# A change to a kernel

A Trainium2 kernel in raw Bass. Each change is traced through the code before it is run; then its result is given, and at the end why.

## The inputs

From the reference program:

~~~python
D_MODEL = 1024
BATCH = 1
SEQ = 512
DEPTH = 2
ATTN_HEADS = 8
HEAD_DIM = 64
ATTN_WIDTH = ATTN_HEADS * HEAD_DIM
DILATED_PATTERNS = ((128, 1), (512, 4), (2048, 16))
REL_BUCKETS = 32
REL_MAX_DISTANCE = 1024
SSD_HEADS = 16
SSD_HEADDIM = 64
SSD_INNER = SSD_HEADS * SSD_HEADDIM
SSD_GROUPS = 2
SSD_STATE = 128
SSD_XBC = SSD_INNER + 2 * SSD_GROUPS * SSD_STATE
SSD_CONV = 7
SSD_CHUNK = 128
SC_WIDTH = 512
SC_CONV = 3
MIX_WIDTH = ATTN_WIDTH + SSD_INNER + SC_WIDTH
N_IN = 3 * ATTN_WIDTH + SSD_INNER + SSD_XBC + 2 * SSD_HEADS + 3 * SC_WIDTH
D_FF = 2816
FFN_CONV = 3
EPS = 1e-6
NEG_INF = -1e30
kernel_name = "hybrid_dilated_ssd_shortconv_encoder"
_drawn_inputs = setup_inputs
def setup_inputs(seed: int = 0) -> dict:
    key = jax.random.key(seed)
    ks = jax.random.split(key, 24)
    nrm = lambda k, shape: jax.random.normal(k, shape, jnp.float32)
    dt0 = jnp.exp(jax.random.uniform(ks[8], (DEPTH, 2, SSD_HEADS), jnp.float32,
                                     math.log(1e-3), math.log(1e-1)))
    return {
        "x": nrm(ks[0], (BATCH, SEQ, D_MODEL)),
        "rel_table": 0.5 * nrm(ks[1], (REL_BUCKETS, ATTN_HEADS)),
        "norm1_g": 1.0 + 0.1 * nrm(ks[2], (DEPTH, D_MODEL)),
        "w_in": nrm(ks[3], (DEPTH, D_MODEL, N_IN)) * D_MODEL ** -0.5,
        "q_norm_g": 1.0 + 0.1 * nrm(ks[4], (DEPTH, HEAD_DIM)),
        "k_norm_g": 1.0 + 0.1 * nrm(ks[5], (DEPTH, HEAD_DIM)),
        "ssd_conv_w": nrm(ks[6], (DEPTH, SSD_CONV, SSD_XBC)) * SSD_CONV ** -0.5,
        "ssd_conv_b": 0.01 * nrm(ks[7], (DEPTH, SSD_XBC)),
        "ssd_dt_bias": dt0 + jnp.log(-jnp.expm1(-dt0)),
        "ssd_a_log": jnp.log(jax.random.uniform(ks[9], (DEPTH, 2, SSD_HEADS), jnp.float32, 1.0, 16.0)),
        "ssd_d": 1.0 + 0.1 * nrm(ks[10], (DEPTH, SSD_HEADS)),
        "ssd_norm_g": 1.0 + 0.1 * nrm(ks[11], (DEPTH, SSD_INNER)),
        "sc_conv_w": nrm(ks[12], (DEPTH, SC_CONV, SC_WIDTH)) * SC_CONV ** -0.5,
        "sc_conv_b": 0.01 * nrm(ks[13], (DEPTH, SC_WIDTH)),
        "w_out": nrm(ks[14], (DEPTH, MIX_WIDTH, D_MODEL)) * MIX_WIDTH ** -0.5,
        "norm2_g": 1.0 + 0.1 * nrm(ks[15], (DEPTH, D_MODEL)),
        "ffn_w_up": nrm(ks[16], (DEPTH, D_MODEL, 2 * D_FF)) * D_MODEL ** -0.5,
        "ffn_conv_w": nrm(ks[17], (DEPTH, FFN_CONV, 2 * D_FF)) * FFN_CONV ** -0.5,
        "ffn_conv_b": 0.01 * nrm(ks[18], (DEPTH, 2 * D_FF)),
        "ffn_w_down": nrm(ks[19], (DEPTH, D_FF, D_MODEL)) * D_FF ** -0.5,
    }
def setup_inputs(seed=0):
    import zlib
    import numpy as np
    out = dict(_drawn_inputs(seed))
    spreads = {}
    factors = {'q_norm_g': 6.744,
     'k_norm_g': 5.996,
     'ssd_conv_b': 3.958,
     'sc_conv_b': 8.0,
     'ffn_conv_b': 6.478}
    for name, (base, spread) in spreads.items():
        noise = np.random.default_rng([zlib.crc32(name.encode()), seed]).standard_normal(out[name].shape)
        drawn = base * np.exp(spread * noise) if base else spread * noise
        out[name] = __import__('jax').numpy.asarray(drawn.astype(out[name].dtype))
    for name, factor in factors.items():
        out[name] = (out[name] * factor).astype(out[name].dtype)
    return out
~~~

## The kernel

This version passes the check below. Parts that the changes do not touch are left out, as marked.

~~~python
import math
from contextlib import ExitStack
import numpy as np
import concourse.bass as bass
from concourse import mybir
F32, F32R = mybir.dt.float32, mybir.dt.float32r
ACT, ALU = mybir.ActivationFunctionType, mybir.AluOpType
P = 128
D_MODEL, SEQ, DEPTH = 1024, 512, 2
HEADS, HEAD_DIM = 8, 64
PATTERNS = ((128, 1), (512, 4), (2048, 16))
BUCKETS, MAX_DISTANCE = 32, 1024
SSD_HEADS, SSD_GROUPS = 16, 2
# ... lines 14 to 18 left out
CHUNK = KT * P
FF_T = D_FF // P
DOWN_C = -(-FF_T // KT)
# ... lines 22 to 39 left out
XBC_ORDER = (8, 9, 10, 11, 0, 1, 2, 3, 4, 5, 6, 7)
CHUNKS = ([("qk", n) for n in range(8)] + [("dt", 0)] + [("v", j) for j in range(4)] + [("xbc", n) for n in XBC_ORDER]
          + [("sc", j) for j in range(12)] + [("z", t) for t in range(8)] + [("o1", m) for m in range(8)]
          + [("o2", m) for m in range(8)] + [("up", j) for j in range(2 * FF_T)] + [("dn", i) for i in range(DOWN_C * KT)])
NCH = len(CHUNKS)
POS = {c: i for i, c in enumerate(CHUNKS)}
SLOTS = CHUNKS[POS["sc", 0]:POS["o2", 0]]
TILES = ([("qk", n) for n in range(8)] + [("dt", 0)] + [("xbc", n) for n in XBC_ORDER] + [("sc", j) for j in range(12)]
         + [("z", t) for t in range(8)] + [("o1", m) for m in range(8)] + [("o2", h) for h in range(16)] + [("up", j) for j in range(2 * FF_T)] + [("down", m) for m in range(KT)])
def _tile_banks():
# ... lines 50 to 56 stand in the diff
        used[last] += 1
    return place, used
TILE_BANK, BANK_USES = _tile_banks()
XBC_BANK7 = sum(TILE_BANK["xbc", n][0] == 7 for n in XBC_ORDER)
UNITS = 4 * HEADS
PAIRS = UNITS // 2
BLOCKS_BEFORE = [11 * (p + 1) // 2 for p in range(PAIRS)]
LAST_PAIR = {n: min(p for p in range(PAIRS) if BLOCKS_BEFORE[p] >= KT * n) for n in range(1, 12)}
def head_of(u):
    return 2 * (u // 8) + u % 2, u % 8 // 2
GROUP_AT = (2, 14)
ROWS_AT = {GROUP_AT[h // 8] + 3 + h % 8: h for h in range(SSD_HEADS)}
PAIR_AT = {GROUP_AT[t // 4] + 5 + 2 * (t % 4): t for t in range(SSD_HEADS // 2)}
NORMS = ("norm1", "ssd0", "ssd1", "norm2")
class Count:
    def __init__(self, handle, per, now):
        self.handle, self.per, self.now = handle, per, now
    def at(self, k):
        return self.handle, self.now[0] * self.per + k
class Steps:
    def __init__(self, eng, sem):
        self.eng, self.sem, self.n = eng, sem, 0
    def __call__(self, ins):
        ins.then_inc(self.sem, 1)
        self.n += 1
        self.eng.wait_ge(self.sem, self.n)
def build_trunk(nc, a):
    ctx = ExitStack()
    now = [0]
    def sb(name, shape, dt=F32):
        return ctx.enter_context(nc.sbuf_tensor(f"sb_{name}", shape, dt))
    def region(name, kb, *parts):
        found = {}
        for n, at, shape, dt in parts:
            assert at * 1024 + 4 * math.prod(shape[1:]) <= kb * 1024, n
            with ExitStack() as st:
                if at:
                    st.enter_context(nc.sbuf_tensor(f"pad_{n}", [P, int(at * 256)], F32))
# ... lines 95 to 97 left out
    def sem(name, per=0):
        return Count(ctx.enter_context(nc.semaphore(name)), per, now)
# ... lines 100 to 105 left out
    W = sb("w_raw", [P, 2, CHUNK])
    WHI = sb("w_hi", [P, 2, CHUNK], F32R)
    WLO = sb("w_lo", [P, 2, CHUNK], F32R)
# ... lines 109 to 150 left out
    XT, SIN, BT, CS, EA, CB, E = (rm[n] for n in ("x_tok", "s_in", "b_tok", "cs", "exp_cs", "cb", "e"))
    HEAD_E = (E[:, 0, :, :], E[:, 1, :, :], SQ[:, :, :])
    SCC, CX, SCA, SCP, Z = (rm[n] for n in ("sc_c", "sc_cx", "sc_acc", "sc_prod", "z"))
# ... lines 154 to 160 left out
    BANK = ctx.enter_context(nc.psum_tensor("banks", [P, 8, SEQ], F32))
    def bank(i):
        return BANK[:, i, :]
    scratch = nc.dram_tensor("bias_rows", [HEADS, COPIES, REL], F32).ap()
    con_landed, setup_landed = sem("con_landed"), sem("setup_landed")
    gains_landed, par_landed = sem("gains_landed"), sem("par_landed")
    x_landed = [sem(f"x_landed{i}") for i in range(4)]
    x_stored = sem("x_stored")
    sel_done, eps_done = sem("sel_done"), sem("eps_done")
    bias_mm, bias_row = sem("bias_mm"), sem("bias_row")
    bias_stored = sem("bias_stored")
    bias_landed = [sem(f"bias_landed{i}", 32) for i in range(4)]
    w_landed = [sem("w_landed0"), sem("w_landed1")]
    w_hi, w_lo, w_used = sem("w_hi", NCH), sem("w_lo", NCH), sem("w_used", NCH)
    evac = {b: sem(f"evac{b}", BANK_USES[b]) for b in BANK_USES}
    dve_step = sem("dve_step")
    sq_done, sq_added, ss_done = sem("sq_done", 16), sem("sq_added", 14), sem("ss_done", 4)
    ln_done, root_done, square_done = sem("ln_done", 4), sem("root_done", 4), sem("square_done", 1)
    n_hi, n_lo = sem("n_hi", 16), sem("n_lo", 16)
    y_sq, y_tree, y_hi, y_lo = sem("y_sq", 8), sem("y_tree", 4), sem("y_hi", 8), sem("y_lo", 8)
    x_part, x_added, o2_first = sem("x_part", 8), sem("x_added", 8), sem("o2_first", 8)
    qk_sq, qk_ss, qk_ln, qk_root, qk_norm = (sem(n, 8) for n in ("qk_sq_done", "qk_ss", "qk_ln", "qk_root", "qk_norm"))
    qk_high, qk_low = sem("qk_high", 8), sem("qk_low", 8)
    dt_row, r_col = sem("dt_row", 1), sem("r_col", 1)
    xbc_scaled, up_scaled, sca_scaled = sem("xbc_scaled", 12), sem("up_scaled", 2 * FF_T), sem("sca_scaled", 4)
    v_copied = sem("v_copied", 4)
    tap_first, tap_done, silu_done = sem("tap_first", 12), sem("tap_done", 12 * 5), sem("silu_done", 3)
    cx_tap, sca_done, sc_hi, sc_lo = sem("cx_tap", 4), sem("sca_done", 8), sem("sc_hi_done", 4), sem("sc_lo_done", 4)
    at_qk, at_neg, at_exp, at_p = (sem(n, UNITS) for n in ("at_qk", "at_neg", "at_exp", "at_p"))
    at_tr, at_ptc = sem("at_tr", UNITS), sem("at_ptc", UNITS)
    at_pv, at_hi, at_lo = sem("at_pv", UNITS), sem("at_hi", 4), sem("at_lo", 4)
    dt_tr, dt_x, dt_e, dt_w, dt_ln, a_exp, dt_done, lndt_done, da_done = (
        sem(n, 1) for n in ("dt_tr", "dt_x", "dt_e", "dt_w", "dt_ln", "a_exp", "dt_done", "lndt_done", "da_done"))
    cs_mm, cs_row, cs_hi, cs_lo, cs_tr, cs_col, dec_mm, dec_exp, ws_done = (
        sem(n, 1) for n in ("cs_mm", "cs_row", "cs_hi_done", "cs_lo_done", "cs_tr", "cs_col", "dec_mm", "dec_exp", "ws_done"))
    tok_tr, tok_copied = sem("tok_tr", 10), sem("tok_copied", 10)
    cb_mm, cb_done, xs_done, st_mm, sin_done = sem("cb_mm", 2), sem("cb_done", 4), sem("xs_done", 12), sem("st_mm", 12), sem("sin_done", 12)
    ab_mm, seg_read, seg_done, e_done, ea_done, g_done, gs_done, y_mm = (
        sem(n, SSD_HEADS) for n in ("ab_mm", "seg_read", "seg_done", "e_done", "ea_done", "g_done", "gs_done", "y_mm"))
    yo_mm, y_read, t_read, z_copied, y_comb = (sem(n, 8) for n in ("yo_mm", "y_read", "t_read", "z_copied", "y_comb"))
    z_done = sem("z_done", 2)
    ff_tap, ff_silu, ff_hi, ff_lo = sem("ff_tap", 2 * FF_T), sem("ff_silu_done", FF_T), sem("ff_hi_done", FF_T), sem("ff_lo_done", FF_T)
    def head_e(h):
        return HEAD_E[h % 8 % 3]
    def par(col, n=1):
        return PAR[:, now[0], col:col + n]
    def column(d, h):
# ... lines 208 to 213 left out
    def _(sp):
# ... lines 215 to 224 left out
        def load(pos, src, row, n=CHUNK):
            g = now[0] * NCH + pos
            if g >= 2:
                sp.wait_ge(w_lo.handle, g - 1)
            sp.dma_start(W[:, g % 2, 0:n], src[row, :, 0:n]).then_inc(w_landed[g % 2].handle, 16)
        for layer in range(DEPTH):
            now[0] = layer
            for pos, (kind, i) in enumerate(CHUNKS):
                if kind == "dt":
                    g = layer * NCH + pos
                    sp.wait_ge(w_lo.handle, g - 1)
                    sp.dma_start(W[:, g % 2, 0:512].rearrange("p (a n) -> p a n", a=2),
                                 a["w_dt"][2 * layer:2 * layer + 2, :, :].rearrange("a p n -> p a n"))\
                        .then_inc(w_landed[g % 2].handle, 16)
                elif kind in ("o1", "o2"):
                    load(pos, a["w_out"], layer * 2 * KT + OUT_ORDER.index((i, int(kind[1]) - 1)))
                elif kind == "up":
                    load(pos, a["w_up"], layer * 2 * FF_T + i)
                elif kind == "dn":
                    last = i % DOWN_C == DOWN_C - 1
                    load(pos, a["w_down"], layer * DOWN_C * KT + i, (FF_T - (DOWN_C - 1) * KT) * P if last else CHUNK)
                else:
                    first = {"qk": C_QK, "v": C_V, "xbc": C_XBC, "z": C_Z, "sc": C_SC}[kind]
                    load(pos, a["w_in"], layer * C_DT + first + i)
                if layer == 0 and (kind, i) == ("qk", 0):
# ... lines 250 to 252 left out
                if layer == 0 and (kind, i) == ("qk", 1):
# ... lines 254 to 257 left out
                if (kind, i) == ("v", 2):
                    if layer == 0:
# ... lines 260 to 263 left out
                for h in range(4, HEADS):
                    if kind == "xbc" and XBC_ORDER.index(i) == 2 + BLOCKS_BEFORE[4 * (h // 2 - 1) - 2] // KT:
# ... lines 266 to 268 left out
        for m in range(KT):
            b, k = TILE_BANK["down", m]
            sp.wait_ge(*evac[b].at(k + 1))
            sp.dma_start(out_rows[:, m, :], X[:, m, :]).then_inc(x_stored.handle, 16)
        sp.wait_ge(x_stored.handle, 16 * KT)
    @block.gpsimd
    def _(pool):
        g = nc.gpsimd
        def w_low(n):
            pool.wait_ge(w_hi.handle, n + 1)
# ... lines 279 to 284 stand in the diff
            pool.wait_ge(*y_sq.at(4 * grp + 4))
            g.tensor_tensor(SQS[:, 0:2, :], SQS[:, 0:2, :], SQS[:, 2:4, :], ALU.add).then_inc(y_tree.handle, 1)
            pool.wait_ge(*y_tree.at(2 * grp + 1))
            g.tensor_tensor(SQS[:, 0, :], SQS[:, 0, :], SQS[:, 1, :], ALU.add).then_inc(y_tree.handle, 1)
        def scale_states(n):
# ... lines 290 to 296 left out
            g.tensor_tensor(SQ[:, j % 2, :].rearrange("p (h e) -> p h e", e=64), XT[:, c, :].rearrange("p (h e) -> p h e", e=64),
                            WS[:, c, col:col + 8].unsqueeze(2).to_broadcast([P, 8, 64]), ALU.mult).then_inc(xs_done.handle, 1)
        def add_directions(h):
            pool.wait_ge(*g_done.at(h + 1))
            g.tensor_tensor(head_e(h)[:, 0, :], head_e(h)[:, 0, :], head_e(h)[:, 1, :], ALU.add).then_inc(gs_done.handle, 1)
        def add_backward(t):
            pool.wait_ge(*y_read.at(t + 1))
            g.tensor_tensor(XC[:, t, 0:SEQ - P], XC[:, t, 0:SEQ - P], T[:, 1, 0:SEQ - P], ALU.add).then_inc(t_read.handle, 1)
        def gate(t):
            pool.wait_ge(*t_read.at(t + 1))
            pool.wait_ge(*z_done.at(t // 4 + 1))
            g.tensor_tensor(XC[:, t, :], XC[:, t, :], Z[:, t % 4, :], ALU.mult).then_inc(y_comb.handle, 1)
        w_low(0)
        w_low(1)
        for layer in range(DEPTH):
            now[0] = layer
            for pos in range(POS["sc", 0]):
                low_after(*CHUNKS[pos])
                if layer == 0 and CHUNKS[pos] == ("qk", 2):
                    pool.wait_ge(bias_row.handle, 2)
# ... lines 317 to 323 stand in the diff
                    g.tensor_tensor(rm["ml_sc"][:, t, :], SCP[:, :], rm["mh_sc"][:, t, :].bitcast(F32), ALU.subtract)\
                        .then_inc(sc_lo.handle, 1)
                for grp in range(SSD_GROUPS):
                    if 0 <= s - GROUP_AT[grp] < 3:
                        for j in range(2):
                            scale_states(6 * grp + 2 * (s - GROUP_AT[grp]) + j)
                if s in ROWS_AT:
                    add_directions(ROWS_AT[s])
# ... lines 332 to 343 left out
            for m in range(KT):
                low_after("o2", m)
            for j in range(2 * FF_T):
                low_after("up", j)
                if j % 2 == 1:
                    t = j // 2
                    pool.wait_ge(*ff_hi.at(t + 1))
                    g.tensor_tensor(FLO[:, t, :], FP[:, :], FHI[:, t, :].bitcast(F32), ALU.subtract).then_inc(ff_lo.handle, 1)
            for i in range(DOWN_C * KT):
                low_after("dn", i)
    @block.scalar
    def _(act):
        sc = nc.scalar
        def w_high(n):
            act.wait_ge(w_landed[n % 2].handle, 16 * (n // 2 + 1))
            sc.activation(WHI[:, n % 2, :], W[:, n % 2, :], ACT.Copy).then_inc(w_hi.handle, 1)
        def high_after(kind, i):
            act.wait_ge(*w_used.at(POS[kind, i] + 1))
            n = now[0] * NCH + POS[kind, i] + 2
            if n < DEPTH * NCH:
# ... lines 364 to 372 left out
        def root(name, src, mean_scale):
# ... lines 374 to 378 left out
            sc.activation(dst, dst, ACT.Exp, scale=-0.5).then_inc(root_done.handle, 1)
        def scan_square(t):
            act.wait_ge(*y_comb.at(t + 1))
            if t >= 4:
                act.wait_ge(*ss_done.at(NORMS.index("ssd0") + 1))
            sc.activation(SQS[:, t % 4, :], XC[:, t, :], ACT.Square).then_inc(y_sq.handle, 1)
        def scan_high(t):
            act.wait_ge(*y_comb.at(t + 1))
            sc.activation(mixed("h", 8 + t), XC[:, t, :], ACT.Copy, scale=par(PA_SNG + t)).then_inc(y_hi.handle, 1)
        def qk_root_of(n):
# ... lines 389 to 392 left out
            sc.activation(QKSQ[:, n, :], QKSQ[:, n, :], ACT.Exp, scale=-0.5).then_inc(qk_root.handle, 1)
# ... lines 394 to 417 left out
        for layer in range(DEPTH):
# ... lines 419 to 432 left out
            for n in range(8):
                b, k = TILE_BANK["qk", n]
                high_after("qk", n)
                act.wait_ge(*evac[b].at(k + 1))
# ... lines 437 to 450 left out
            sc.activation(SM[:, 1, :], SM[:, 1, :], ACT.Exp).then_inc(dt_e.handle, 1)
            sc.activation(par(PA_ALOG, 64), par(PA_ALOG, 64), ACT.Exp).then_inc(a_exp.handle, 1)
# ... lines 453 to 464 left out
            high_after("xbc", XBC_ORDER[0])
            centre_tap(0)
            for p in range(PAIRS):
# ... lines 468 to 476 left out
                for n in range(1, 12):
                    if LAST_PAIR[n] == p:
                        high_after("xbc", XBC_ORDER[n])
                if p and p % 4 == 0:
                    at_out(p // 4 - 1)
            centre_tap(11)
# ... lines 483 to 488 stand in the diff
                    act.wait_ge(*cs_mm.at(1))
                    sc.activation(T[0:64, 0, :], BANK[0:64, 2, :], ACT.Copy).then_inc(cs_row.handle, 1)
                    sc.activation(CS[0:64, :], BANK[0:64, 2, :], ACT.Copy).then_inc(cs_hi.handle, 1)
                    act.wait_ge(*dec_mm.at(1))
                    sc.activation(EW[:, :, :], bank(4).rearrange("p (c n) -> p c n", n=P), ACT.Exp).then_inc(dec_exp.handle, 1)
                    for b in (0, 1, 7):
                        last = max(k for (kd, _), (bk, k) in TILE_BANK.items() if kd == "xbc" and bk == b)
                        act.wait_ge(*evac[b].at(last + 1))
                    for part in (BC[:, :, :], XC[:, 0:4, :], XC[:, 4:8, :]):
                        sc.activation(part, part, ACT.Silu).then_inc(silu_done.handle, 1)
                    sc.preload_act_table_set("natural_log_exp_and_others")
                if s in GROUP_AT:
                    grp = GROUP_AT.index(s)
                    for n in range(5):
# ... lines 503 to 518 stand in the diff
                    act.wait_ge(*evac[b].at(n + 1))
                    if t:
# ... lines 521 to 543 stand in the diff
                    act.wait_ge(*x_added.at(KT - 1))
                    for k in range(4, KT - 1):
                        norm_high(1, k)
                high_after("o2", m)
                if m == 0:
                    root("ssd1", bank(6), 1.0 * SSD_GROUPS / SSD_W)
# ... lines 550 to 558 left out
            for j in range(2 * FF_T):
                t, col = j // 2, PA_FF + 4 * j
                b, _ = TILE_BANK["up", j]
                high_after("up", j)
# ... lines 563 to 569 left out
                if j % 2 == 1:
                    b, n = TILE_BANK["up", j - 1]
                    act.wait_ge(*evac[b].at(n + 1))
                    if t:
                        act.wait_ge(*ff_hi.at(t))
                    sc.activation(FS[:, :], FG[:, t % 2, :], ACT.Silu).then_inc(ff_silu.handle, 1)
            for i in range(DOWN_C * KT):
                high_after("dn", i)
                if i % DOWN_C == DOWN_C - 1 and layer + 1 < DEPTH:
                    b, n = TILE_BANK["down", i // DOWN_C]
                    act.wait_ge(*evac[b].at(n + 1))
                    now[0] = layer + 1
                    norm_high(0, i // DOWN_C)
                    norm_square(0, i // DOWN_C)
                    now[0] = layer
    @block.vector
    def _(dve):
# ... lines 587 to 590 left out
        def setup():
            dve.wait_ge(con_landed.handle, 16)
            v.tensor_tensor(SEL[:, :], con["ident"][:, 0:64], con["ident"][:, 64:128], ALU.add).then_inc(sel_done.handle, 1)
            for r in range(2):
                dve.wait_ge(bias_mm.handle, r + 1)
                v.tensor_tensor(rm["bias_row"][:, 512 * r:512 * r + 512], BANK[0:HEADS, 4 + r, :],
                                rm["log_count"][:, 512 * r:512 * r + 512], ALU.add).then_inc(bias_row.handle, 1)
            dve.wait_ge(par_landed.handle, 16)
        def norm_low(norm, k):
            dve.wait_ge(*n_hi.at(KT * norm + k + 1))
            v.scalar_tensor_tensor(HLO[:, k, :], X[:, k, :], par((PA_N1, PA_N2)[norm] + k), HHI[:, k, :].bitcast(F32),
                                   ALU.mult, ALU.subtract).then_inc(n_lo.handle, 1)
# ... lines 603 to 608 left out
            dve.wait_ge(*sq_done.at(k + 1))
            if k >= 2:
                dve.wait_ge(*sq_added.at(k - 1))
            v.tensor_tensor(SQ[:, 0, :], SQ[:, 0, :] if k >= 2 else QKSQ[:, 0, :], QKSQ[:, k, :], ALU.add).then_inc(sq_added.handle, 1)
        def scan_low(t):
# ... lines 614 to 619 stand in the diff
            b, _ = TILE_BANK["xbc", XBC_ORDER[i]]
            dve.wait_ge(*w_used.at(POS["xbc", XBC_ORDER[i]] + 1))
            v.tensor_tensor(bank(b), bank(b), RSTD, ALU.mult).then_inc(xbc_scaled.handle, 1)
        def tap(i, m):
            n = XBC_ORDER[i]
            b, _ = TILE_BANK["xbc", n]
# ... lines 626 to 633 left out
            ins = v.scalar_tensor_tensor(acc[:, lo:hi], src[:, lo + o:hi + o], par(PA_CONV7 + 8 * n + t), acc[:, lo:hi],
                                         ALU.mult, ALU.add)
            if m == 5:
                ins.then_inc(evac[b].handle, 1)
            else:
                ins.then_inc(tap_done.handle, 1)
        def qk_scale(n):
            src = (Q, K)[n // 4][:, n % 4, :]
            dve.wait_ge(*qk_root.at(n + 1))
            dve.wait_ge(*evac[TILE_BANK["qk", n][0]].at(TILE_BANK["qk", n][1] + 1))
            v.scalar_tensor_tensor(src, src, par((PA_QG, PA_KG)[n // 4]), QKSQ[:, n, :], ALU.mult, ALU.mult)\
                .then_inc(qk_norm.handle, 1)
        def split_low(n):
            dve.wait_ge(*qk_high.at(n + 1))
            v.tensor_tensor((QLO, KLO)[n // 4][:, n % 4, :], (Q, K)[n // 4][:, n % 4, :], (QHI, KHI)[n // 4][:, n % 4, :].bitcast(F32),
                            ALU.subtract).then_inc(qk_low.handle, 1)
        def at_neg_max(u):
# ... lines 651 to 656 left out
            v.tensor_tensor_reduce(S[:, u % 2, :], bank(2 + u % 2), BIAS[:, h % 4, at:at + SEQ], scale=-1.0, scalar=3e38,
                                   op0=ALU.add, op1=ALU.min, accum_out=NEGMAX[:, u % 4:u % 4 + 1]).then_inc(at_neg.handle, 1)
        def at_normalize(u):
            dve.wait_ge(*at_exp.at(u + 1))
            col = slice(u % 4, u % 4 + 1)
            step(v.reciprocal(RDEN[:, col], DEN[:, col]))
            v.tensor_scalar(PR[:, u % 4, :], PR[:, u % 4, :], RDEN[:, col], None, ALU.mult).then_inc(at_p.handle, 1)
        def at_low(t):
            dve.wait_ge(*at_hi.at(t + 1))
            v.tensor_tensor(rm["ml_at"][:, t, :], bank(6), rm["mh_at"][:, t, :].bitcast(F32), ALU.subtract).then_inc(at_lo.handle, 1)
        def chunks(x):
            return x.rearrange("p (c l) -> p c l", l=P)
        def seg(h):
            grp, n = h // 8, h % 8
            dve.wait_ge(*ab_mm.at(h + 1))
            if n >= 3:
                dve.wait_ge(*y_mm.at(8 * grp + 2 * ((n - 3) // 2) + 2))
            elif grp:
                dve.wait_ge(*y_mm.at(8))
            if n % 3 == 2:
                dve.wait_ge(*st_mm.at(6 * grp + 6))
            columns = AS[:, :, h:h + DIR + 1:DIR].rearrange("p c d -> p d c").unsqueeze(3).to_broadcast([P, 2, QT, P])
            v.tensor_tensor(head_e(h).rearrange("p d (c l) -> p d c l", l=P),
                            BANK[:, 2:4, :].rearrange("p d (c l) -> p d c l", l=P), columns, ALU.subtract).then_inc(seg_read.handle, 1)
            dve.wait_ge(*seg_read.at(h + 1))
            v.tensor_scalar(head_e(h), head_e(h), 80.0, None, ALU.min).then_inc(seg_done.handle, 1)
        def weigh(h):
            dve.wait_ge(*e_done.at(h + 1))
            v.tensor_tensor(head_e(h), head_e(h), CB[:, :, :], ALU.mult).then_inc(g_done.handle, 1)
        def combine(t):
            dve.wait_ge(*y_mm.at(2 * t + 2))
            step(v.scalar_tensor_tensor(XC[:, t, :], XC[:, t, :], par(PA_D + t), bank(6 + t % 2), ALU.mult, ALU.add))
            dve.wait_ge(*yo_mm.at(t + 1))
            dve.wait_ge(*ea_done.at(2 * t + 2))
            spans = (slice(P, SEQ), slice(0, SEQ - P))
            if t:
                dve.wait_ge(*t_read.at(t))
            for d in range(2):
                step(v.tensor_tensor(T[:, d, spans[d]], BANK[:, 4 + d, spans[d]], EA[:, t % 2, d, :], ALU.mult))
            v.tensor_tensor(XC[:, t, spans[0]], XC[:, t, spans[0]], T[:, 0, spans[0]], ALU.add).then_inc(y_read.handle, 1)
        def mask_products(grp):
            dve.wait_ge(*cb_mm.at(grp + 1))
            for d in range(2):
                v.tensor_tensor(chunks(CB[:, d, :]), chunks(bank(6)), con[("le", "ge")[d]].unsqueeze(1).to_broadcast([P, QT, P]),
                                ALU.mult).then_inc(cb_done.handle, 1)
        def state_in(n):
# ... lines 703 to 712 left out
            step(v.tensor_tensor(T[:, d, :].rearrange("p (h e) -> p h e", e=64), SIN[:, d, i - 1, :].rearrange("p (h e) -> p h e", e=64),
                                 EW[:, c, col:col + 8].unsqueeze(2).to_broadcast([P, 8, 64]), ALU.mult))
            dve.wait_ge(*st_mm.at(n + 1))
            v.tensor_tensor(SIN[:, d, i, :], bank(4 + d), T[:, d, :], ALU.add).then_inc(sin_done.handle, 1)
        for layer in range(DEPTH):
            now[0] = layer
            if layer == 0:
# ... lines 720 to 726 left out
            for n in range(8):
                b, _ = TILE_BANK["qk", n]
                dve.wait_ge(*w_used.at(POS["qk", n] + 1))
                v.tensor_tensor((Q, K)[n // 4][:, n % 4, :], bank(b), RSTD, ALU.mult).then_inc(evac[b].handle, 1)
                if n == 0:
                    v.tensor_tensor(RSTD2, RSTD, RSTD, ALU.mult).then_inc(square_done.handle, 1)
                    v.tensor_copy(T[64:128, 0, :], RS[64:128, 0, :]).then_inc(dt_row.handle, 1)
                if n == 0 and layer == 0:
# ... lines 735 to 740 left out
            dve.wait_ge(*w_used.at(POS["dt", 0] + 1))
            v.tensor_tensor(T[0:64, 0, :], BANK[0:64, b, :], RS[0:64, 0, :], ALU.mult).then_inc(evac[b].handle, 1)
# ... lines 743 to 754 left out
            v.tensor_tensor(SM[:, 1, :], SM[:, 1, :], dtf, ALU.subtract).then_inc(dt_x.handle, 1)
# ... lines 756 to 769 left out
            v.scalar_tensor_tensor(DA[:, :, :], DT[:, :, :], -1.0, par(PA_ALOG, 64).unsqueeze(1).to_broadcast([P, QT, 64]),
                                   ALU.mult, ALU.mult).then_inc(da_done.handle, 1)
# ... lines 772 to 791 left out
            for s, (kind, i) in enumerate(SLOTS):
                if s == 0:
                    at_low(3)
                    dve.wait_ge(*cs_hi.at(1))
                    v.tensor_tensor(CS[64:128, :], BANK[0:64, 2, :], CS[0:64, :].bitcast(F32), ALU.subtract).then_inc(cs_lo.handle, 1)
                    dve.wait_ge(*dec_exp.at(1))
                    v.tensor_tensor(WS[:, :, :], EW[:, :, 0:64], DT[:, :, :], ALU.mult).then_inc(ws_done.handle, 1)
                if s == 1:
                    dve.wait_ge(*cs_tr.at(1))
                    dve.wait_ge(*lndt_done.at(1))
                    step(v.tensor_tensor(AS[:, :, :].rearrange("p c n -> p (c n)"), BANK[:, 3, 0:256], SM[:, 2, :], ALU.subtract))
                    dve.sem_inc(cs_col.handle, 1)
                if s in ROWS_AT:
                    seg(ROWS_AT[s])
# ... lines 806 to 811 left out
                b, n = TILE_BANK[kind, i]
                if kind == "sc" and i % 3 == 0:
                    dve.wait_ge(*w_used.at(POS[kind, i] + 1))
                    if s == 0:
                        dve.wait_ge(*square_done.at(1))
                    v.tensor_tensor(SCC[:, :], bank(b), RSTD2, ALU.mult).then_inc(evac[b].handle, 1)
                if kind == "sc" and i % 3 == 1:
                    b0, n0 = TILE_BANK[kind, i - 1]
                    dve.wait_ge(*w_used.at(POS[kind, i] + 1))
                    dve.wait_ge(*evac[b0].at(n0 + 1))
                    v.tensor_tensor(CX[:, :], bank(b), SCC[:, :], ALU.mult).then_inc(evac[b].handle, 1)
                if kind == "sc" and i % 3 == 2:
                    t = i // 3
                    dve.wait_ge(*w_used.at(POS[kind, i] + 1))
                    if t:
                        dve.wait_ge(*sc_lo.at(t))
                    v.tensor_tensor(bank(b), bank(b), RSTD, ALU.mult).then_inc(sca_scaled.handle, 1)
                    dve.wait_ge(*sca_scaled.at(t + 1))
                    v.tensor_tensor(SCP[:, :], bank(b), SCA[:, :], ALU.mult).then_inc(evac[b].handle, 1)
                    dve.wait_ge(*evac[b].at(n + 1))
                    v.tensor_copy(rm["mh_sc"][:, t, :], SCP[:, :]).then_inc(sc_hi.handle, 1)
                if kind == "o1":
                    dve.wait_ge(*w_used.at(POS[kind, i] + 1))
# ... lines 835 to 840 stand in the diff
                    t = i // 3
                    dve.wait_ge(*cx_tap.at(t + 1))
                    for tp, o in ((0, -1), (2, 1)):
                        lo, hi = max(0, -o), SEQ - max(0, o)
                        v.scalar_tensor_tensor(SCA[:, lo:hi], CX[:, lo + o:hi + o], par(PA_SC + 4 * t + tp), SCA[:, lo:hi],
                                               ALU.mult, ALU.add).then_inc(sca_done.handle, 1)
                        dve.wait_ge(*sca_done.at(2 * t + 1 + tp // 2))
                if kind == "z":
                    dve.wait_ge(*w_used.at(POS[kind, i] + 1))
                    if i < 4:
                        dve.wait_ge(*sc_lo.at(4))
                    else:
                        dve.wait_ge(*y_comb.at(i - 3))
# ... lines 854 to 861 stand in the diff
                dve.wait_ge(*evac[b1].at(n1 + 1))
                for half in range(2):
                    b, n = TILE_BANK["o2", 2 * m + half]
                    root_ready(f"ssd{half}")
                    dve.wait_ge(*(o2_first.at(m + 1) if half == 0 else w_used.at(POS["o2", m] + 1)))
                    if m:
                        dve.wait_ge(*(x_part.at(m) if half == 0 else x_added.at(m)))
                    v.tensor_tensor(T[:, half, :], bank(b), (RSTD2, rm['rstd_ssd1'][:, :])[half], ALU.mult).then_inc(evac[b].handle, 1)
                    dve.wait_ge(*evac[b].at(n + 1))
                    if half:
                        dve.wait_ge(*x_part.at(m + 1))
                    v.tensor_tensor(X[:, m, :], X[:, m, :], T[:, half, :], ALU.add).then_inc((x_part, x_added)[half].handle, 1)
                    if m == KT - 1 and half == 0:
# ... lines 875 to 884 left out
            for j in range(2 * FF_T):
                t, col = j // 2, PA_FF + 4 * j
                b, n = TILE_BANK["up", j]
                acc = (FG, FV)[j % 2][:, t % 2, :]
                dve.wait_ge(*w_used.at(POS["up", j] + 1))
                v.tensor_tensor(bank(b), bank(b), RSTD, ALU.mult).then_inc(up_scaled.handle, 1)
                dve.wait_ge(*ff_tap.at(j + 1))
                step(v.scalar_tensor_tensor(acc[:, 1:SEQ], BANK[:, b, 0:SEQ - 1], par(col), acc[:, 1:SEQ], ALU.mult, ALU.add))
                v.scalar_tensor_tensor(acc[:, 0:SEQ - 1], BANK[:, b, 1:SEQ], par(col + 2), acc[:, 0:SEQ - 1], ALU.mult, ALU.add)\
                    .then_inc(evac[b].handle, 1)
                if j % 2 == 1:
                    dve.wait_ge(*evac[b].at(n + 1))
# ... lines 897 to 899 left out
                    step(v.tensor_tensor(FP[:, :], FS[:, :], acc, ALU.mult))
                    v.tensor_copy(FHI[:, t, :], FP[:, :]).then_inc(ff_hi.handle, 1)
            for m in range(KT):
                b, n = TILE_BANK["down", m]
                dve.wait_ge(*w_used.at(POS["dn", DOWN_C * m + DOWN_C - 1] + 1))
                v.tensor_tensor(X[:, m, :], bank(b), X[:, m, :], ALU.add).then_inc(evac[b].handle, 1)
                if layer + 1 < DEPTH:
                    now[0] = layer + 1
# ... lines 908 to 912 left out
    def _(pe):
# ... lines 914 to 923 left out
        def tile_bank(kind, i):
            b, k = TILE_BANK[kind, i]
            if now[0] or k:
                pe.wait_ge(*evac[b].at(k))
            return b
        def weights(kind, i):
            pe.wait_ge(*w_lo.at(POS[kind, i] + 1))
            return (now[0] * NCH + POS[kind, i]) % 2
        def block_of(kind, i, k, width=P):
# ... lines 933 to 938 left out
        def tile(kind, i, width=P, head=None):
# ... lines 940 to 946 left out
        def scan_sum(grp):
            pe.wait_ge(*y_tree.at(2 * grp + 2))
            if grp == 0:
                pe.wait_ge(*y_read.at(7))
            else:
                pe.wait_ge(*root_done.at(NORMS.index("ssd0") + 1))
# ... lines 953 to 961 left out
        def values(j):
            s = weights("v", j)
            for c in range(QT):
                at = slice(P * c, P * c + P)
                for k in range(2):
                    cols = slice(512 * k, 512 * k + 512)
                    ins = products(bank(2 + c), HHI[:, 2 * j + k, at], HLO[:, 2 * j + k, at], WHI[:, s, cols], WLO[:, s, cols],
                                   j == 0 and k == 0, j == 3 and k == 1)
            ins.then_inc(w_used.handle, 1)
        def qk_pair(p):
            if p:
                pe.wait_ge(*at_neg.at(2 * p))
            for n, (qs, ks) in enumerate(((QHI, KHI), (QLO, KHI), (QHI, KLO))):
                for u in (2 * p, 2 * p + 1):
                    h, qt = head_of(u)
                    hs = slice(64 * (h % 2), 64 * (h % 2) + 64)
# ... lines 978 to 980 left out
        def turn(u):
# ... lines 982 to 984 left out
            for j in range(QT):
                ins = transpose(BANK[:, 4 + u % 2, P * j:P * j + P], PR[:, u % 4, P * j:P * j + P], con["ident"])
            ins.then_inc(at_tr.handle, 1)
        def pv(p):
# ... lines 989 to 992 left out
            for j in range(QT):
                for u in (2 * p, 2 * p + 1):
                    h, half = 2 * t + u % 2, 64 * (u % 2)
                    ins = mm(BANK[half:half + 64, 6, P * qt:P * qt + P], V[:, j, 64 * h:64 * h + 64], PTS[:, u % 4, j, :],
# ... lines 997 to 999 left out
        def cumulate():
            pe.wait_ge(*da_done.at(1))
            pe.wait_ge(*at_neg.at(UNITS))
            for c in range(QT):
                for d in range(2):
                    ins = mm(BANK[DIR * d:DIR * d + DIR, 2, P * c:P * c + P], DA[:, c, DIR * d:DIR * d + DIR],
# ... lines 1006 to 1008 left out
            for c in range(QT):
                for d in range(2):
                    mm(BANK[:, 4, P * c + DIR * d:P * c + DIR * d + DIR], con[("gt", "lt")[d]],
                       DA[:, c, DIR * d:DIR * d + DIR], start=True, stop=True)
                ins = mm(BANK[:, 4, P * c + 64:P * c + P], con["ones"], DA[:, c, :], start=True, stop=True)
            ins.then_inc(dec_mm.handle, 1)
        def to_tokens(grp):
            pe.wait_ge(*silu_done.at(2 + grp))
            if grp:
                pe.wait_ge(*y_read.at(4))
                pe.wait_ge(*ea_done.at(8))
                pe.wait_ge(*seg_done.at(8))
            else:
                pe.wait_ge(*cs_lo.at(1))
                pe.wait_ge(*cs_row.at(1))
                pe.wait_ge(*dec_exp.at(1))
                pe.wait_ge(*at_lo.at(4))
                pe.wait_ge(*evac[7].at(XBC_BANK7))
            for c in range(QT):
                ins = transpose(BANK[:, 2, P * c:P * c + P], BC[:, grp, P * c:P * c + P], con["ident"])
            ins.then_inc(tok_tr.handle, 1)
            for c in range(QT):
                for m in range(4):
                    ins = transpose(BANK[:, 4 + c, P * m:P * m + P], XC[:, 4 * grp + m, P * c:P * c + P], con["ident"])
                ins.then_inc(tok_tr.handle, 1)
        def chunk_products(grp):
            pe.wait_ge(*tok_copied.at(5 * grp + 5))
            for c in range(QT):
                at = slice(P * c, P * c + P)
                ins = mm(BANK[:, 6, at], BC[:, grp, at], BC[:, 2 + grp, at], start=True, stop=True)
# ... lines 1039 to 1041 left out
            d, c = direction_chunk(j)
            pe.wait_ge(*xs_done.at(n + 1))
            if j >= 2:
                pe.wait_ge(*sin_done.at(n - 1))
            mm(bank(4 + d), BT[:, c, :], SQ[:, j % 2, :], start=True, stop=True).then_inc(st_mm.handle, 1)
# ... lines 1047 to 1053 stand in the diff
            if h % 8 == 0:
                pe.wait_ge(*tok_copied.at(5 * (h // 8) + 1))
            if h == 0:
                pe.wait_ge(sel_done.handle, 1)
            for d in range(2):
                ins = mm(bank(2 + d), SEL[:, column(d, h):column(d, h) + 1].to_broadcast([P, P]), CS[:, :], start=True, stop=True)
            ins.then_inc(ab_mm.handle, 1)
        def within(t):
            pe.wait_ge(*gs_done.at(2 * t + 2))
            if t % 4 == 0:
                pe.wait_ge(*cb_done.at(2 * (t // 4) + 2))
            if t >= 2:
                pe.wait_ge(*y_read.at(t - 1))
            for c in range(QT):
                for h in (2 * t, 2 * t + 1):
                    half = 64 * (h % 2)
                    ins = mm(BANK[half:half + 64, 6 + t % 2, P * c:P * c + P], XT[:, c, 64 * (h % 8):64 * (h % 8) + 64],
                             head_e(h)[:, 0, P * c:P * c + P], start=True, stop=True)
                    if c == QT - 1:
                        ins.then_inc(y_mm.handle, 1)
        def from_states(t):
            grp, at = t // 4, slice(P * (t % 4), P * (t % 4) + P)
            pe.wait_ge(*sin_done.at(6 * grp + 6))
            if t:
                pe.wait_ge(*y_read.at(t))
            for i in range(QT - 1):
                for d in range(2):
                    c = i + 1 if d == 0 else QT - 2 - i
                    ins = mm(BANK[:, 4 + d, P * c:P * c + P], SIN[:, d, i, at], BC[:, 2 + grp, P * c:P * c + P],
                             start=True, stop=True)
            ins.then_inc(yo_mm.handle, 1)
        def output_first(m, head):
            s, b = weights("o1", m), tile_bank("o1", m)
            for k in range(KT):
                if k == KT // 2 and head is not None:
                    row_sums(head)
                at = slice(P * k, P * k + P)
                ins = products(bank(b), WHI[:, s, at], WLO[:, s, at], mixed("h", k), mixed("l", k), k == 0, k == KT - 1)
            ins.then_inc(w_used.handle, 1)
        def output_scan(m):
            s = weights("o2", m)
            for grp in range(SSD_GROUPS):
                b = tile_bank("o2", 2 * m + grp)
                for k in range(4):
                    if m == 0:
                        pe.wait_ge(*y_lo.at(4 * grp + k + 1))
                    at = slice(P * (4 * grp + k), P * (4 * grp + k) + P)
                    ins = products(bank(b), WHI[:, s, at], WLO[:, s, at], mixed("h", 8 + 4 * grp + k), mixed("l", 8 + 4 * grp + k),
                                   k == 0, k == 3)
                ins.then_inc((o2_first, w_used)[grp].handle, 1)
        for layer in range(DEPTH):
            now[0] = layer
            for n in range(8):
                for k in range(KT):
# ... lines 1108 to 1114 stand in the diff
                if n == 1 and layer == 0:
                    bias_rows()
                if n >= 1:
                    qk_sum(n - 1)
            tile("dt", 0, 64)
            qk_sum(7)
            values(0)
            b, n = TILE_BANK["dt", 0]
            pe.wait_ge(*evac[b].at(n + 1))
            pe.wait_ge(*dt_row.at(1))
            pe.wait_ge(*qk_ln.at(7))
            for c in range(QT):
                ins = transpose(BANK[:, 6, P * c:P * c + P], T[:, 0, P * c:P * c + P], con["ident"])
# ... lines 1128 to 1131 left out
            for k in range(KT):
                block_of("xbc", XBC_ORDER[0], k)
# ... lines 1134 to 1140 left out
            for p in range(PAIRS):
                if p + 1 < PAIRS:
                    qk_pair(p + 1)
                for upto in (BLOCKS_BEFORE[p] - 2, BLOCKS_BEFORE[p]):
                    while done < upto:
                        block_of("xbc", XBC_ORDER[1 + done // KT], done % KT)
# ... lines 1147 to 1151 left out
            for s, (kind, i) in enumerate(SLOTS):
                if kind == "o1":
                    output_first(i, ROWS_AT.get(s))
                else:
                    tile(kind, i, head=ROWS_AT.get(s))
# ... lines 1157 to 1159 left out
                if s == 1:
                    pe.wait_ge(*cs_row.at(1))
                    for c in range(QT):
                        ins = transpose(BANK[:, 3, 64 * c:64 * c + 64], T[0:64, 0, P * c:P * c + P], con["ident"][0:64, 0:64])
# ... lines 1164 to 1177 left out
            pe.wait_ge(*y_read.at(8))
# ... lines 1179 to 1227 left out
def kernel(x, rel_table, norm1_g, w_in, q_norm_g, k_norm_g, ssd_conv_w, ssd_conv_b, ssd_dt_bias, ssd_a_log, ssd_d,
# ... lines 1229 to 1236 left out
    sc = np.stack([_blocks(m, KT) for m in (wc, wxin, wb)], axis=2).reshape(DEPTH, 12, P, CHUNK)
# ... lines 1238 to 1243 left out
    up = np.stack(np.split(_blocks(f(ffn_w_up), KT), 2, axis=1), axis=2)
# ... lines 1245 to 1278 left out
~~~

## The check

Each version is built for the chip and then run in the instruction-level simulator with its race detector on. The run must end, and the outputs must be finite and agree with the reference within bounds. A version can fail by a data race, a semaphore race, a deadlock, NaN or inf, wrong values, a read of memory that it has not written, or a refusal by the build. The simulator fills memory that was never written with NaN and refuses most reads of bytes that still belong to an earlier tile.

## Change 1, to the kernel above

~~~diff
--- before.py
+++ after.py
@@ -50,7 +50,7 @@
     place, used, last = {}, {0: 0, 1: 0, 7: 0}, 1
     for kind, i in TILES:
         if kind in ("xbc", "o2", "up"):
-            last = (1, 7, 0)[(XBC_ORDER.index(i) if kind == "xbc" else i) % 3]
+            last = (1, 7, 0)[{"xbc": XBC_ORDER.index(i) if kind == "xbc" else 0, "o2": i, "up": i + 1}[kind] % 3]
         else:
             last = 1 - last % 7
         place[kind, i] = last, used[last]
@@ -279,6 +279,8 @@
             g.tensor_tensor(WLO[:, n % 2, :], W[:, n % 2, :], WHI[:, n % 2, :].bitcast(F32), ALU.subtract).then_inc(w_lo.handle, 1)
         def low_after(kind, i):
             n = now[0] * NCH + POS[kind, i] + 2
+            if (kind, i) == ("o2", 0):
+                pool.wait_ge(w_lo.handle, n)
             if n < DEPTH * NCH:
                 w_low(n)
         def sum_squares(grp):
@@ -317,7 +319,6 @@
                     g.dma_start(scratch[:, :, :], rm["bias_row"][:, :].unsqueeze(1).to_broadcast([HEADS, COPIES, REL]))\
                         .then_inc(bias_stored.handle, 16)
             for s, (kind, i) in enumerate(SLOTS):
-                low_after(kind, i)
                 if kind == "sc" and i % 3 == 2:
                     t = i // 3
                     pool.wait_ge(*sc_hi.at(t + 1))
@@ -483,6 +484,22 @@
             at_evac(UNITS - 2)
             at_evac(UNITS - 1)
             for s, (kind, i) in enumerate(SLOTS):
+                if s in ROWS_AT:
+                    h = ROWS_AT[s]
+                    half = slice(64 * (h % 2), 64 * (h % 2) + 64)
+                    act.wait_ge(*seg_read.at(h + 1))
+                    if h >= 4:
+                        act.wait_ge(*y_read.at(h // 2 - 1))
+                    sc.activation(EA[half, (h // 2) % 2, :, :].rearrange("p d l -> p (d l)"),
+                                  BANK[half, 2:4, :].rearrange("p b s -> p (b s)")[:, P:P + 768], ACT.Exp).then_inc(ea_done.handle, 1)
+                    act.wait_ge(*seg_done.at(h + 1))
+                    sc.activation(head_e(h), head_e(h), ACT.Exp).then_inc(e_done.handle, 1)
+                if s and SLOTS[s - 1] in (("z", 3), ("z", 7)):
+                    for last in (SLOTS[s - 1][1] - 1, SLOTS[s - 1][1]):
+                        b, n = TILE_BANK["z", last]
+                        act.wait_ge(*evac[b].at(n + 1))
+                    sc.activation(Z[:, :, :], Z[:, :, :], ACT.Silu).then_inc(z_done.handle, 1)
+                    sc.preload_act_table_set("natural_log_exp_and_others")
                 high_after(kind, i)
                 if s == 0:
                     at_out(3)
@@ -503,16 +520,6 @@
                         act.wait_ge(*tok_tr.at(5 * grp + n + 1))
                         dst = BT[:, :, :].rearrange("p c n -> p (c n)") if n == 0 else XT[:, n - 1, :]
                         sc.activation(dst, bank((2, 4, 5, 6, 7)[n]), ACT.Copy).then_inc(tok_copied.handle, 1)
-                if s in ROWS_AT:
-                    h = ROWS_AT[s]
-                    half = slice(64 * (h % 2), 64 * (h % 2) + 64)
-                    act.wait_ge(*seg_read.at(h + 1))
-                    if h >= 4:
-                        act.wait_ge(*y_read.at(h // 2 - 1))
-                    sc.activation(EA[half, (h // 2) % 2, :, :].rearrange("p d l -> p (d l)"),
-                                  BANK[half, 2:4, :].rearrange("p b s -> p (b s)")[:, P:P + 768], ACT.Exp).then_inc(ea_done.handle, 1)
-                    act.wait_ge(*seg_done.at(h + 1))
-                    sc.activation(head_e(h), head_e(h), ACT.Exp).then_inc(e_done.handle, 1)
                 if kind == "sc" and i % 3 == 1:
                     t = i // 3
                     b, n = TILE_BANK[kind, i]
@@ -521,23 +528,19 @@
                         act.wait_ge(*sc_hi.at(t))
                     sc.activation(SCA[:, :], CX[:, :], ACT.Identity, bias=par(PA_SC + 4 * t + 3), scale=par(PA_SC + 4 * t + 1))\
                         .then_inc(cx_tap.handle, 1)
-                if kind == "z" and i % 4 == 3:
-                    for last in (i - 1, i):
-                        b, n = TILE_BANK[kind, last]
-                        act.wait_ge(*evac[b].at(n + 1))
-                    sc.activation(Z[:, :, :], Z[:, :, :], ACT.Silu).then_inc(z_done.handle, 1)
-                    sc.preload_act_table_set("natural_log_exp_and_others")
                 if 20 <= s < 24:
                     scan_square(s - 20)
                     scan_high(s - 20)
+                if s == 25:
+                    act.wait_ge(*y_read.at(8))
+                    for t in range(4, 7):
+                        scan_high(t)
                 if s == 26:
+                    scan_high(7)
                     root("ssd0", bank(6), 1.0 * SSD_GROUPS / SSD_W)
                     for t in range(4, 7):
                         scan_square(t)
             scan_square(7)
-            act.wait_ge(*y_read.at(8))
-            for t in range(4, 8):
-                scan_high(t)
             for m in range(KT):
                 if m == KT - 1:
                     act.wait_ge(*o2_first.at(KT))
@@ -614,6 +617,11 @@
             dve.wait_ge(*y_hi.at(t + 1))
             v.scalar_tensor_tensor(mixed("l", 8 + t), XC[:, t, :], par(PA_SNG + t), mixed("h", 8 + t).bitcast(F32),
                                    ALU.mult, ALU.subtract).then_inc(y_lo.handle, 1)
+        def low_after(kind, i):
+            n = now[0] * NCH + POS[kind, i] + 2
+            dve.wait_ge(w_hi.handle, n + 1)
+            dve.wait_ge(w_lo.handle, n)
+            v.tensor_tensor(WLO[:, n % 2, :], W[:, n % 2, :], WHI[:, n % 2, :].bitcast(F32), ALU.subtract).then_inc(w_lo.handle, 1)
         def root_ready(name):
             dve.wait_ge(*root_done.at(NORMS.index(name) + 1))
         def xbc_scale(i):
@@ -835,6 +843,7 @@
                     v.tensor_tensor(X[:, i, :], bank(b), X[:, i, :], ALU.add).then_inc(evac[b].handle, 1)
                 if s in ROWS_AT:
                     weigh(ROWS_AT[s])
+                low_after(kind, i)
                 if s in PAIR_AT:
                     combine(PAIR_AT[s])
                 if kind == "sc" and i % 3 == 1:
@@ -854,8 +863,9 @@
                     v.tensor_tensor(Z[:, i % 4, :], bank(b), RSTD, ALU.mult).then_inc(evac[b].handle, 1)
                 if 20 <= s < 24:
                     scan_low(s - 20)
-            for t in range(4, 8):
-                scan_low(t)
+                if s == 25:
+                    for t in range(4, 8):
+                        scan_low(t)
             dve.wait_ge(*t_read.at(8))
             for m in range(KT):
                 b1, n1 = TILE_BANK["o1", m]
@@ -1047,7 +1057,7 @@
         def row_sums(h):
             if h:
                 pe.wait_ge(*ea_done.at(h))
-                pe.wait_ge(*seg_done.at(h))
+                pe.wait_ge(*seg_read.at(h))
             else:
                 pe.wait_ge(*cs_lo.at(1))
                 pe.wait_ge(*cs_col.at(1))
@@ -1108,7 +1118,7 @@
                     if n == 0:
                         pe.wait_ge(*n_lo.at(k + 1))
                     block_of("qk", n, k)
-                    if (n, k) == (1, 1):
+                    if (n, k) == (1, 1 if layer else 3):
                         if layer == 0:
                             pe.wait_ge(con_landed.handle, 16)
                         norm_sum(0)
~~~

### Trace

1. Hunks in order.
 - `_tile_banks`: "up" now uses `(i + 1) % 3` over banks (1, 7, 0).
 - Pool `low_after`: at ("o2", 0) it first waits for `w_lo` at n. The pool slot loop loses `low_after(kind, i)`.
 - ACT: the EA and head exponentials, and the Silu of Z, move ahead of `high_after`; Z's goes to the next slot. `scan_high(4..6)` goes to s == 25 after `y_read.at(8)`, and `scan_high(7)` to s == 26.
 - DVE: a new `low_after` writes `WLO` in every slot and increments `w_lo`. `scan_low(4..7)` moves to the end of slot 25.
 - PE: `row_sums` waits for `seg_read.at(h)` in place of `seg_done.at(h)`. `norm_sum(0)` comes at (1, 3) in layer 0.

2. Slot numbers. sc is s 0..11, z is 12..19, o1 is 20..27. `ROWS_AT` gives heads 0..7 at s 5..12 and heads 8..15 at 17..24. `PAIR_AT` gives pairs 0..3 at 7, 9, 11, 13 and pairs 4..7 at 19, 21, 23, 25.

3. Banks. up0 is bank 7, up1 bank 0, up2 bank 1. The last o2 tiles are 13 on bank 7, 14 on bank 0 and 15 on bank 1, so the rotation stays three deep. up43 has 44 % 3 = 2, bank 0, so down0 takes 1 - 0 = 1. Formerly up43 was on bank 7 and down0 also got bank 1. Uses by up become 15, 14, 15 for banks 0, 1, 7, and `BANK_USES` feeds the semaphore periods. ACT, DVE and PE all look the bank up in `TILE_BANK`, and `tile_bank` waits for `evac[b].at(k)`. The bank of the second norm sum is left out. The printed lines show no conflict.

4. Can two engines' increments of `w_lo` mix? Let B be the absolute index of sc0. Pool's last low before the slots belongs to the last xbc chunk: index B - 1 + 2 = B + 1, which makes the count B + 2. DVE in slot 0 has n = B + 2 and waits `w_lo.handle, n`, so it is ordered after pool. The middle trip s = 13 has n = B + 15 and waits for B + 15, its own previous completion. Slot 27 has n = B + 29 and leaves B + 30. Pool at ("o2", 0) has n = B + 28 + 2 = B + 30 and waits for exactly that. Every increment is ordered. Layer 1 repeats this with the absolute index. No n overruns, since up and dn chunks follow.

5. Data of the DVE low. It waits `w_hi` n + 1. ACT issued that high after `w_landed` and after `w_used` of chunk n - 2, so `W` has landed and PE no longer reads this half of `WLO`. SP reloads a half of `W` only after `w_lo` reaches g - 1, which counts the low of chunk g - 2. The operands are F32 SBUF views and an F32R output, as in `split_low` on the same engine. These orders hold through semaphores.

6. Does slot s deadlock between ACT and DVE? ACT at s first waits `seg_read` and `seg_done`. Those come from DVE `seg(h)` at the start of slot s, which needs `ab_mm` from the middle of PE tile s. That tile needs `w_lo` of chunk s, made by DVE in slot s - 2. DVE `weigh` then needs `e_done`, now issued before `high_after(s)`. DVE `low_after(s)` needs `w_hi` of s + 2, which ACT gives after `w_used` of s. In the old ACT order `weigh` would also have been reached; the new order only shortens the chain. First trip s = 5: ACT's earlier SCA at s = 4 needs the CX evacuation, which DVE issues before `low_after(4)`. Middle s = 12 and last s = 24 are alike.

7. EA waits. Head 4 at s = 9 needs `y_read.at(1)`, combine(0) in DVE slot 7. Head 8 at s = 17 needs 3, slot 11. Head 14 at s = 23 needs 6, combine(5) in slot 21. All lie in earlier DVE slots.

8. Could `combine(s)` hold DVE while PE needs a DVE low? PE can run tiles s and s + 1 on lows from slots s - 2 and s - 1. The exact slot of `within` is left out. For the first two pairs of each group, PE's row sums two slots later wait for a `seg_read` that is behind that pair's `combine`, so there `within` cannot lie far behind. `seg(3)` at s = 8 wants `y_mm` 2, from within(0), whose `gs_done.at(2)` follows DVE slot 6. State and mask steps sit in omitted lines; their inputs (`tok_copied`, `xs_done`) need new lows only from earlier DVE slots.

9. Z. Z tile 4 at s = 16 waits `y_comb.at(1)`, which needs `z_done` 1. ACT issues that Silu at the start of s = 16, after evacuations of z2 and z3 in DVE slots 14 and 15, and before `high_after`. The second Silu at s = 20 follows the evacuations of slots 18 and 19. The activation before it, `e_done` of head 11, needs DVE `seg(11)` at slot 20, which comes after z7's evacuation. Both are reachable.

10. Slot 25. ACT runs `high_after` first, then waits `y_read.at(8)`. DVE passes `low_after(25)` on that high and reaches `combine(7)`, needing `gs_done.at(16)` from head 15 at slot 24. Then DVE waits `y_hi` up to 8 inside slot 25, while `scan_high(7)` follows ACT's `high_after` of slot 26. Is that a cycle? That high needs `w_used` of tile 26: its weights are low from DVE slot 24, and its bank was freed by the o1 evacuation of slot 24. The load of slot index 28 needs the low of index 26, also from slot 24. `y_comb.at(8)` needs pool after `y_read` 8. `scan_sum(0)` on PE needs `y_tree` 2, fed by squares of slots 20..23. Nothing asks for DVE slot 26, so the chain ends. PE tile 27 uses the low that DVE issued before its scan lows.

11. Storage of `mixed("h", 12..15)` and `mixed("l", 12..15)` is written earlier, before o1 tiles 6 and 7 have read k 0..7. The old place also implied `w_used` of tile 27. The definition of `mixed` is left out. The retained `y_read.at(8)` covers scan operands (XT, SIN, BC, E), and indices 8..15 are distinct from those o1 reads. The counts stay in order: `y_hi` 5, 6, 7, then 8.

12. `row_sums(h)` overwrites banks 2 and 3. From one head of a group to the next, their readers are the subtract of `seg(h-1)`, closed by `seg_read.at(h)`, and the EA exponential, closed by `ea_done.at(h)`. The clamp works only in `head_e`. `to_tokens(1)` keeps `seg_done.at(8)`.

13. `norm_sum(0)` at k = 3 of tile 1 still precedes tile 2, which waits for tile 0's evacuation. Tile 1 itself needs no RSTD, so no circle forms. `(n, k) == (1, 1 if layer else 3)` parses as a pair.

14. Weighing. The riskiest accesses are the DVE writes of `WLO` shared with pool, closed by `dve.wait_ge(w_lo.handle, n)` and the pool wait at ("o2", 0), and the slot 25/26 crossing, closed by lows made in slot 24. The residual risk is hidden aliasing of the second half of the mixed buffers. The forecast is a pass.

Verdict before the run: it passes the check (chance of passing: 82 in 100).

### Result

The version passed the check. It also gave the right result on a Trainium2 chip.

## Why change 1 passed

A near version produced NaN or inf:

~~~text
NonfiniteError: dt.float32@sb_e_set:[[2048, 128], [1, 1024]]_acted has 158 nonfinite elements, 0.12054443359375%
~~~

From that version to this one (the hunks that bear on the fault; 2 others are left out):

~~~diff
--- before.py
+++ after.py
@@ -68,5 +68,4 @@
 ROWS_AT = {GROUP_AT[h // 8] + 3 + h % 8: h for h in range(SSD_HEADS)}
 PAIR_AT = {GROUP_AT[t // 4] + 5 + 2 * (t % 4): t for t in range(SSD_HEADS // 2)}
-EXP_MAX = 3e38
 NORMS = ("norm1", "ssd0", "ssd1", "norm2")
 class Count:
@@ -490,9 +489,10 @@
                     half = slice(64 * (h % 2), 64 * (h % 2) + 64)
                     act.wait_ge(*seg_read.at(h + 1))
-                    sc.activation(head_e(h), head_e(h), ACT.Exp).then_inc(e_done.handle, 1)
                     if h >= 4:
                         act.wait_ge(*y_read.at(h // 2 - 1))
                     sc.activation(EA[half, (h // 2) % 2, :, :].rearrange("p d l -> p (d l)"),
                                   BANK[half, 2:4, :].rearrange("p b s -> p (b s)")[:, P:P + 768], ACT.Exp).then_inc(ea_done.handle, 1)
+                    act.wait_ge(*seg_done.at(h + 1))
+                    sc.activation(head_e(h), head_e(h), ACT.Exp).then_inc(e_done.handle, 1)
                 if s and SLOTS[s - 1] in (("z", 3), ("z", 7)):
                     for last in (SLOTS[s - 1][1] - 1, SLOTS[s - 1][1]):
@@ -687,7 +687,9 @@
             v.tensor_tensor(head_e(h).rearrange("p d (c l) -> p d c l", l=P),
                             BANK[:, 2:4, :].rearrange("p d (c l) -> p d c l", l=P), columns, ALU.subtract).then_inc(seg_read.handle, 1)
+            dve.wait_ge(*seg_read.at(h + 1))
+            v.tensor_scalar(head_e(h), head_e(h), 80.0, None, ALU.min).then_inc(seg_done.handle, 1)
         def weigh(h):
             dve.wait_ge(*e_done.at(h + 1))
-            v.scalar_tensor_tensor(head_e(h), head_e(h), EXP_MAX, CB[:, :, :], ALU.min, ALU.mult).then_inc(g_done.handle, 1)
+            v.tensor_tensor(head_e(h), head_e(h), CB[:, :, :], ALU.mult).then_inc(g_done.handle, 1)
         def combine(t):
             dve.wait_ge(*y_mm.at(2 * t + 2))
~~~

The shared `WLO` ring was the easiest place to break. Pool's last low before the slots leaves `w_lo` at B + 2 (B is the absolute index of sc0), and DVE's first waits for B + 2. DVE leaves B + 30, and Pool at ("o2", 0) waits for B + 30 through `pool.wait_ge(w_lo.handle, n)`. The code decides this.

The moved ACT block keeps `act.wait_ge(*seg_done.at(h + 1))` before `sc.activation(head_e(h), head_e(h), ACT.Exp)`. So Exp reads values cut by `v.tensor_scalar(head_e(h), head_e(h), 80.0, None, ALU.min)`; exp(80) is about 5.5e34, finite in fp32. The near version exponentiated the raw difference and clamped afterwards with `EXP_MAX` in `weigh`. The message names an ACT result in `sb_e_set`, 158 of 128 × 1024 = 131,072 elements, 0.1205%. The clamp to 3e38 came too late for the check, which looks at each activation's output. Likely the elements are ones that `CB`'s mask zeroes; no run shows it.

PE's weaker `seg_read.at(h)` is enough for banks 2 and 3: the clamp touches only `head_e`, and `ea_done.at(h)` covers ACT's bank read.

The trace in hindsight. Steps 4 and 10 decided it: the `w_lo` hand-over and the slot 25/26 crossing both recount correctly, as do the bank uses of step 3. Step 11 is false in part: "written earlier, before o1 tiles 6 and 7 have read k 0..7". For index 15 this fails: `scan_high(7)` comes after `high_after` of slot 26, which waits for `w_used` of o1 tile 6, so only tile 7 can still be reading. Indices 12 to 14 are as stated. The trace named the `seg_done` wait in step 6 and the clamp in step 12, but never asked whether Exp could overflow. Steps 3, 8 and 11 rested partly on left-out lines (norm-sum bank, `within` slot, `mixed`); the pass settles those doubts for the check, and the chip gave the right result.

To carry over. When an Exp block is moved or its waits are thinned, check that the clamp of its argument still comes before it with a wait between; a clamp of the result does not keep the intermediate finite.
